# A change to a kernel

A Trainium2 kernel in Tile for eight cores. Each change is traced through the code before it is run; then its result is given, and at the end why.

## The inputs

From the reference program:

~~~python
D_MODEL = 1024
BATCH = 1
SEQ = 1024
DEPTH = 1
GRID_W = 64
N_HEADS_A = 8
HEAD_DIM = 64
W_ATTN = N_HEADS_A * HEAD_DIM
WIN_H = 8
WIN_W = 16
N_BLOCKS_B = 8
BLOCK_W = 64
W_LRU = N_BLOCKS_B * BLOCK_W
CONV_W = 4
C_LRU = 8.0
SPLITS = (W_ATTN, W_ATTN, W_ATTN, W_ATTN, W_LRU, W_LRU, D_MODEL, D_MODEL)
D_IN = sum(SPLITS)
ALPHA = (2 * DEPTH) ** 0.25
BETA = (8 * DEPTH) ** -0.25
LN_EPS = 1e-5
kernel_name = "hybrid_natten_rglru_deepnorm_encoder"
_drawn_inputs = setup_float32
def setup_float32(seed: int = 0) -> dict:
    key = jax.random.key(0)
    ks = jax.random.split(key, 16)
    f32 = jnp.float32
    D = D_MODEL
    x = jax.random.normal(ks[0], (BATCH, SEQ, D), f32)
    emb_ln_g = 1.0 + 0.01 * jax.random.normal(ks[1], (D,), f32)
    emb_ln_b = 0.01 * jax.random.normal(ks[2], (D,), f32)
    w_in = jax.random.normal(ks[3], (DEPTH, D, D_IN), f32) * D ** -0.5
    rpb = 0.1 * jax.random.normal(ks[4], (DEPTH, N_HEADS_A, 2 * WIN_H - 1, 2 * WIN_W - 1), f32)
    conv_w = jax.random.normal(ks[5], (DEPTH, CONV_W, W_LRU), f32) * CONV_W ** -0.5
    conv_b = 0.01 * jax.random.normal(ks[6], (DEPTH, W_LRU), f32)
    lru_gate_w = jax.random.normal(ks[7], (DEPTH, 2, 2, N_BLOCKS_B, BLOCK_W, BLOCK_W), f32) * BLOCK_W ** -0.5
    lru_gate_b = 0.01 * jax.random.normal(ks[8], (DEPTH, 2, 2, N_BLOCKS_B, BLOCK_W), f32)
    a_c = jax.random.uniform(ks[9], (DEPTH, 2, W_LRU), f32, 0.9, 0.999)
    a_base = a_c ** (1.0 / C_LRU)
    lru_lambda = jnp.log(a_base) - jnp.log1p(-a_base)
    w_branch_attn = jax.random.normal(ks[10], (DEPTH, W_ATTN, D), f32) * (W_ATTN ** -0.5) * BETA
    w_branch_lru = jax.random.normal(ks[11], (DEPTH, W_LRU, D), f32) * (W_LRU ** -0.5) * BETA
    b_merge = 0.01 * jax.random.normal(ks[12], (DEPTH, 2, D), f32)
    w_out = jax.random.normal(ks[13], (DEPTH, D, D), f32) * (D ** -0.5) * BETA
    ln_g = 1.0 + 0.01 * jax.random.normal(ks[14], (DEPTH, D), f32)
    ln_b = 0.01 * jax.random.normal(ks[15], (DEPTH, D), f32)
    return {"x": x, "emb_ln_g": emb_ln_g, "emb_ln_b": emb_ln_b, "w_in": w_in, "rpb": rpb,
            "conv_w": conv_w, "conv_b": conv_b, "lru_gate_w": lru_gate_w, "lru_gate_b": lru_gate_b,
            "lru_lambda": lru_lambda, "w_branch_attn": w_branch_attn, "w_branch_lru": w_branch_lru,
            "b_merge": b_merge, "w_out": w_out, "ln_g": ln_g, "ln_b": ln_b}
def setup_float32(seed=0):
    import zlib
    import numpy as np
    out = dict(_drawn_inputs(seed))
    spreads = {}
    factors = {'emb_ln_g': 5.257,
     'emb_ln_b': 4.091,
     'rpb': 8.0,
     'conv_b': 5.943,
     'lru_gate_b': 64.0,
     'w_branch_attn': 3.997,
     'b_merge': 35.963,
     'ln_g': 33.115,
     'ln_b': 32.956}
    for name, (base, spread) in spreads.items():
        noise = np.random.default_rng([zlib.crc32(name.encode()), seed]).standard_normal(out[name].shape)
        drawn = base * np.exp(spread * noise) if base else spread * noise
        out[name] = __import__('jax').numpy.asarray(drawn.astype(out[name].dtype))
    for name, factor in factors.items():
        out[name] = (out[name] * factor).astype(out[name].dtype)
    return out
def setup_inputs():
    return {k: jnp.asarray(v).astype(jnp.bfloat16) for k, v in setup_float32(0).items()}
~~~

## The kernel

This version passes the check below.

~~~python
import contextlib
import math
import ml_dtypes
import numpy as np
import concourse.bass as bass
import concourse.tile as tile
from concourse import mybir
from concourse.replica_groups import get_cc_xor_peer_info
F32 = mybir.dt.float32
BF = mybir.dt.bfloat16
ACT = mybir.ActivationFunctionType
OP = mybir.AluOpType
AX = mybir.AxisListType
ALPHA = 2.0 ** 0.25
EPS = 1e-5
BIG = -(2.0 ** 20)
S8 = ("core_a", "core_b", "hbm")
GROUPS = [list(range(8))]
def input_shard_spec():
    return {
        "rpb": (None, S8, None, None),
        "conv_w": (None, None, S8),
        "conv_b": (None, S8),
        "lru_gate_w": (None, None, None, S8, None, None),
        "lru_gate_b": (None, None, None, S8, None),
        "lru_lambda": (None, None, S8),
    }
def _mask_tables():
    rows, cols = 16, 64
    rs = np.clip(np.arange(rows) - 4, 0, 8)
    cs = np.clip(np.arange(cols) - 8, 0, 48)
    q = np.zeros((64, rows, cols), np.float32)
    k = np.zeros((64, rows, cols), np.float32)
    for a in range(9):
        q[a] = (rs == a)[:, None]
        kr = np.arange(rows)
        k[a] = np.where((kr >= a) & (kr < a + 8), 0.0, BIG)[:, None]
    for a in range(49):
        q[9 + a] = (cs == a)[None, :]
        kc = np.arange(cols)
        k[9 + a] = np.where((kc >= a) & (kc < a + 16), 0.0, BIG)[None, :]
    q = q.reshape(64, 2, 8, 4, 16)[:, :, ::-1, :, ::-1].transpose(0, 1, 3, 2, 4)
    return np.ascontiguousarray(q.reshape(64, 1024)).astype(ml_dtypes.bfloat16), k.reshape(64, 1024).astype(ml_dtypes.bfloat16)
def _route(arm, r, xor):
    p = get_cc_xor_peer_info(arm.logical, xor)
    return r ^ xor, p.peer_pid, p.peer_routing_id, p.peer_dma_mask
def _split_masks(routes):
    far = [i for i, t in enumerate(routes) if t[3] != 0xFFFF]
    near = [i for i, t in enumerate(routes) if t[3] == 0xFFFF]
    used = 0
    masks = [0] * len(routes)
    for i in far + near:
        n = 0
        for e in range(16):
            if n < 2 and (routes[i][3] >> e) & 1 and not (used >> e) & 1:
                masks[i] |= 1 << e
                used |= 1 << e
                n += 1
        assert n == 2
    return masks
def _ap(t, offset, dims):
    return bass.AP(t, offset, dims)
def kernel(tc, ins, outs):
    nc = tc.nc
    out = outs[0]
    x = ins["x"]
    w_in = ins["w_in"]
    ET = mybir.EngineType
    def hd(a):
        return a.tensor if isinstance(a, bass.AP) else a
    qm_np, km_np = _mask_tables()
    bf = ml_dtypes.bfloat16
    ident_d = nc.inline_tensor(np.eye(128).astype(bf), name="ident_c")
    qm_d = nc.inline_tensor(qm_np, name="qmask_c")
    km_d = nc.inline_tensor(km_np, name="kmask_c")
    sel = np.zeros((128, 2, 128), np.float32)
    sel[4:6, 0] = 1.0
    sel[64:128, 1, 0:64] = np.eye(64)
    sel_d = nc.inline_tensor(sel.reshape(128, 256).astype(bf), name="sel_c")
    pid = {}
    with contextlib.ExitStack() as es:
        cp = es.enter_context(tc.sbuf_pool(name="const", bufs=1))
        wk = es.enter_context(tc.sbuf_pool(name="work", bufs=2))
        wk4 = es.enter_context(tc.sbuf_pool(name="work4", bufs=4))
        pm = es.enter_context(tc.psum_pool(name="pmm", bufs=4))
        pt = es.enter_context(tc.psum_pool(name="ptr", bufs=3))
        pv = es.enter_context(tc.psum_pool(name="ppv", bufs=1))
        dp = es.enter_context(tc.tile_pool(name="dram", bufs=1, space=bass.MemoryType.DRAM))
        es.enter_context(tc.manual_schedule(engines={ET.PE, ET.Activation, ET.SP, ET.DVE}))
        def T(name, shape, dt=BF):
            return cp.tile(shape, dt, name=name)
        xall = T("xall", [128, 8, 1024])
        wr = T("wr", [128, 3, 8, 128])
        BASES = [2560, 2048, 512, 1024, 0, 1536]
        ident2 = T("ident2", [128, 128])
        ident = ident2[:, :]
        vecs = T("vecs", [32, 128])
        selt = T("selt", [128, 2, 128])
        def xload(t0, n):
            nc.sync.dma_start(xall[:, t0:t0 + n, :], x[0, t0 * 128:(t0 + n) * 128, :].rearrange("(i p) f -> p i f", p=128))
        def wslice(j):
            nc.sync.dma_start(wr[:, j // 2, :, 64 * (j % 2):64 * (j % 2) + 64], w_in[0].rearrange("(k p) c -> p k c", p=128)[:, :, bass.ds(pid["sp"] * 64 + BASES[j], 64)])
        xo = T("xo", [128, 1024])
        PAD = 160
        rpad = dp.tile([1, PAD * 2 + 465], BF, name="rpad")
        rph = ins["rpb"][0, 0].rearrange("a b -> (a b)").unsqueeze(0)
        rt = rpad[:, :]
        nc.sync.dma_start(ident2[:], ident_d[:, :])
        xload(0, 2)
        nc.sync.dma_start(vecs[0:8, :], ins["emb_ln_g"][:].rearrange("(k p) -> k p", p=128))
        nc.sync.dma_start(vecs[8:16, :], ins["emb_ln_b"][:].rearrange("(k p) -> k p", p=128))
        nc.sync.dma_start(vecs[16:32, :], ins["b_merge"][0].rearrange("t (k p) -> (t k) p", p=128))
        xload(2, 2)
        pid["sp"] = nc.sync.partition_id()
        for j in range(2):
            wslice(j)
        nc.sync.dma_start(xo[:], x[0, bass.ds(pid["sp"] * 128, 128), :])
        for j in range(2, 4):
            wslice(j)
        nc.sync.dma_start(selt[:], sel_d[:, :].rearrange("p (a b) -> p a b", a=2))
        for t in (4, 6):
            xload(t, 2)
        for j in range(4, 6):
            wslice(j)
        nc.sync.dma_start(rpad[:, PAD:PAD + 465], rph)
        nc.sync.dma_start(_ap(rt.tensor, rt.offset + 0, [[PAD + 465, 2], [1, PAD]]), _ap(rph.tensor, rph.offset, [[0, 2], [1, PAD]]))
        nc.scalar.preload_act_table_set("natural_log_exp_and_others")
        warm = T("warm", [128, 512])
        nc.vector.memset(warm[:], 0.0)
        epsc = T("epsc", [128, 4], F32)
        for c, val in enumerate((EPS, EPS / (ALPHA * ALPHA), 1e-30, math.log(0.5))):
            nc.vector.memset(epsc[:, c:c + 1], val)
        u2 = T("u2", [128, 1027])
        nc.gpsimd.memset(u2[:, 0:2], 0.0)
        nc.gpsimd.memset(u2[:, 1024:1027], 0.0)
        gw = T("gw", [128, 2, 128])
        nc.gpsimd.memset(gw[:], 0.0)
        bz = T("bz", [128, 8, 2])
        cw = T("cw", [128, 4])
        for d in range(2):
            nc.gpsimd.dma_start(cw[64 * d:64 * d + 64], _ap(hd(ins["conv_w"]), 0, [[1, 64], [64, 4]]), allow_slow_non_contiguous=True)
        lam = T("lam", [128, 1])
        nc.gpsimd.dma_start(lam[:], ins["lru_lambda"][0].rearrange("a c -> (a c)").unsqueeze(1))
        cb = T("cb", [128, 1])
        nc.gpsimd.dma_start(cb[:], _ap(hd(ins["conv_b"]), 0, [[0, 2], [1, 64], [1, 1]]), allow_slow_non_contiguous=True)
        gb = T("gb", [128, 2])
        qT = T("qT", [128, 1024])
        kT = T("kT", [128, 1024])
        def warmup(n):
            ps = pm.tile([128, 512], F32, name="mm")
            for _ in range(n):
                nc.tensor.matmul(ps[:], warm[:, 0:128], warm[:], start=True, stop=True)
        warmup(10)
        vT = T("vT", [128, 32], F32)
        vB = T("vB", [128, 16])
        hb = T("hb", [128, 16], F32)
        def vec_prep():
            vps = pm.tile([128, 32], BF, name="mm")
            nc.tensor.transpose(vps[:], vecs[:], ident[0:32, 0:32])
            nc.vector.tensor_copy(vB[:], vps[:, 0:16])
            nc.vector.tensor_copy(bz[:], vps[:, 0:16].rearrange("p (a k) -> p k a", a=2))
            nc.vector.tensor_copy(vT[:], vps[:])
            nc.vector.tensor_scalar(hb[:], vps[:, 16:32], 0.5, None, OP.mult)
        wrow = T("wrow", [128, 3, 128])
        wcol = T("wcol", [128, 3, 128])
        nc.gpsimd.memset(wcol[:], 0.0)
        def sums(cs):
            c0, n = cs[0], len(cs)
            ps = pm.tile([128, n, 2], F32, name="mm")
            for c in cs:
                for k in range(8):
                    nc.tensor.matmul(ps[:, c - c0, :], wr[:, c, k, :], bz[:, k, :], start=(k == 0), stop=(k == 7))
            cs_ = slice(c0, c0 + n)
            nc.vector.tensor_scalar(wcol[:, cs_, 0:2], ps[:, :, 0:1].broadcast_to([128, n, 2]), -1.0, None, OP.mult)
            nc.vector.scalar_tensor_tensor(wcol[:, cs_, 2:3], ps[:, :, 0:1], -1.0, wcol[:, cs_, 0:1], OP.mult, OP.subtract)
            nc.vector.tensor_copy(wcol[:, cs_, 3:4], ps[:, :, 1:2])
        stp = {}
        def sums_t_mm(cs):
            stp[cs[0]] = pm.tile([128, len(cs), 128], BF, name="mm")
            for c in cs:
                nc.tensor.transpose(stp[cs[0]][:, c - cs[0], :], wcol[:, c, :], ident)
        def sums_t_ev(cs):
            nc.vector.tensor_copy(wrow[:, cs[0]:cs[0] + len(cs), :], stp[cs[0]][:])
        xT = T("xT", [128, 8, 1024])
        mvs = T("mvs", [128, 2], F32)
        rstd = T("rstd", [128, 1], F32)
        cols = T("cols", [128, 128])
        rowo = T("rowo", [32, 128])
        rows6 = T("rows6", [128, 1024])
        nc.gpsimd.memset(cols[:], 0.0)
        nc.gpsimd.memset(rows6[32:64, :], 0.0)
        nc.gpsimd.memset(rows6[64:128, :], 0.0)
        rsb = T("rsb", [128, 1024], F32)
        def stats_a():
            st = wk.tile([128, 2, 6], F32, name="st")
            for c in range(2):
                nc.vector.bn_stats(st[:, c, :], xo[:, c * 512:(c + 1) * 512])
            nc.vector.bn_aggr(mvs[:], st[:].rearrange("p a b -> p (a b)"))
            lv = wk.tile([128, 1], F32, name="lv")
            nc.scalar.activation(lv[:], mvs[:, 1:2], ACT.Ln, bias=epsc[:, 0:1])
            nc.scalar.activation(rstd[:], lv[:], ACT.Exp, scale=-0.5)
            nc.scalar.activation(cols[:, 3:4], lv[:], ACT.Exp, scale=0.5)
            nc.vector.tensor_copy(cols[:, 0:3:2], mvs[:, 0:1].broadcast_to([128, 2]))
            nc.vector.tensor_tensor(cols[:, 1:2], mvs[:, 0:1], cols[:, 0:1], OP.subtract)
        def stats_b():
            nc.vector.tensor_copy(cols[:, 4:5], rstd[:])
            nc.vector.tensor_tensor(cols[:, 5:6], rstd[:], cols[:, 4:5], OP.subtract)
            nc.vector.scalar_tensor_tensor(mvs[:, 1:2], mvs[:, 0:1], -1.0, rstd[:], OP.mult, OP.mult)
        def stats_send():
            ps = pm.tile([128, 128], BF, name="mm")
            nc.tensor.transpose(ps[:], cols[:], ident)
            nc.vector.tensor_copy(rowo[:], ps[0:32, :])
            with tc.collective(replica_groups=GROUPS, shared_outs=[rows6[0:32, :]], sems=1) as cc:
                (recv,) = cc.sems
                for arm in tc.SwitchCoreId([ET.Pool], n=128):
                    r = arm.logical % 8
                    routes = [_route(arm, r, xr) for xr in range(8)]
                    masks = _split_masks(routes)
                    cc.remote_dma_fused([
                        bass.RemoteDMATransfer(dma_engine_mask=m, src=rowo[:],
                                               dst=bass.Dst(rows6[0:32, r * 128:(r + 1) * 128], rid=rid, pnc=pnc, write_sem=recv.sem))
                        for (dst, pnc, rid, _), m in zip(routes, masks)])
                cc.wait_inc(recv, 16, acquire=[rows6[0:32, :]])
        ho = T("ho", [128, 8, 128])
        xn = T("xn", [128, 1024])
        def own_norm():
            nc.vector.tensor_scalar(xn[:], xo[:], rstd[:], mvs[:, 1:2], OP.mult, OP.add)
        def own_tr():
            tp = pm.tile([128, 8, 128], BF, name="mm")
            for k in range(8):
                nc.tensor.transpose(tp[:, k, :], xn[:, k * 128:(k + 1) * 128], ident)
            return tp
        def own_ev(tp, ks):
            for k in ks:
                nc.vector.tensor_scalar(ho[:, k, :], tp[:, k, :], vT[:, k:k + 1], vT[:, 8 + k:9 + k], OP.mult, OP.add)
        rbp = {}
        def row_bc_mm(hf):
            rbp[hf] = pm.tile([128, 512], F32, name="mm")
            nc.tensor.matmul(rbp[hf][:], selt[:, 0, :], rows6[:, HS[hf]], start=True, stop=True)
        def row_bc_ev(hf):
            nc.scalar.activation(rsb[:, HS[hf]], rbp[hf][:], ACT.Copy)
        HS = [slice(0, 512), slice(512, 1024)]
        def tr_tiles():
            return [pt.tile([128, 2, 512], BF, name="tr") for _ in range(3)] + [pv.tile([128, 2, 512], BF, name="pv")]
        def tr_mm(trs, hf, kk, pr):
            for k2 in range(2):
                k = 2 * kk + k2
                for i in (2 * pr, 2 * pr + 1):
                    nc.tensor.transpose(trs[kk][:, k2, i * 128:(i + 1) * 128], xall[:, 4 * hf + i, k * 128:(k + 1) * 128], ident)
        def tr_ev(trs, hf, k, act):
            tr = trs[k // 2]
            if act:
                nc.scalar.activation(xT[:, k, HS[hf]], tr[:, k % 2, :], ACT.Copy, scale=vT[:, k:k + 1])
            else:
                nc.vector.tensor_scalar(xT[:, k, HS[hf]], tr[:, k % 2, :], vT[:, k:k + 1], None, OP.mult)
        def proj(hf, c, ps=None, ks=range(8)):
            if ps is None:
                ps = pm.tile([128, 512], F32, name="mm")
            for k in ks:
                nc.tensor.matmul(ps[:], wr[:, c, k, :], xT[:, k, HS[hf]], start=(k == 0), stop=False)
            return ps
        def proj_end(ps, hf, c):
            nc.tensor.matmul(ps[:], wrow[:, c, :], rows6[:, HS[hf]], start=False, stop=True)
        K0 = [0, 8, 24, 32]
        zb = T("zb", [64, 1024])
        szb = T("szb", [64, 1024])
        za = T("za", [128, 1024])
        sza = T("sza", [128, 1024])
        vN = T("vN", [128, 1024])
        vTt = T("vTt", [128, 4, 16, 32])
        def ev_u2(ps, hf):
            sl = HS[hf]
            nc.vector.tensor_tensor(u2[0:64, 2 + hf * 512:2 + hf * 512 + 512], ps[64:128, :], rsb[64:128, sl], OP.mult)
            nc.scalar.activation(u2[64:128, 1 + hf * 512:1 + hf * 512 + 512], u2[0:64, 2 + hf * 512:2 + hf * 512 + 512], ACT.Copy)
        def ev_zb(ps, hf):
            sl = HS[hf]
            nc.vector.tensor_tensor(zb[:, sl], ps[0:64, :], rsb[0:64, sl], OP.mult)
            nc.scalar.activation(szb[:, sl], zb[:, sl], ACT.Tanh, scale=0.5)
            nc.gpsimd.tensor_tensor(szb[:, sl], szb[:, sl], zb[:, sl], OP.mult)
            nc.gpsimd.tensor_tensor(szb[:, sl], szb[:, sl], zb[:, sl], OP.add)
        def ev_k(ps, hf):
            sl = HS[hf]
            nc.vector.scalar_tensor_tensor(kT[0:64, sl], ps[0:64, :], 0.125, rsb[0:64, sl], OP.mult, OP.mult)
        def ev_v(ps, hf):
            sl = HS[hf]
            nc.vector.scalar_tensor_tensor(vN[64:128, sl], ps[64:128, :], 0.25 / ALPHA, rsb[64:128, sl], OP.mult, OP.mult)
            vn3 = vN[:, :].rearrange("p (r c) -> p r c", c=64)
            for g in range(4):
                nc.gpsimd.tensor_copy(vTt[64:128, g, 8 * hf:8 * hf + 8, :], vn3[64:128, 8 * hf:8 * hf + 8, K0[g]:K0[g] + 32])
        def ev_q(ps, hf):
            sl = HS[hf]
            src = ps[0:64, :].rearrange("p (r g c) -> p r g c", g=4, c=16)[:, ::-1, :, ::-1]
            rsv = rsb[0:64, sl].rearrange("p (r g c) -> p r g c", g=4, c=16)[:, ::-1, :, ::-1]
            dst = qT[0:64, sl].rearrange("p (g r c) -> p r g c", g=4, c=16)
            nc.vector.tensor_tensor(dst, src, rsv, OP.mult)
        def ev_za(ps, hf):
            sl = HS[hf]
            nc.vector.tensor_tensor(za[64:128, sl], ps[64:128, :], rsb[64:128, sl], OP.mult)
        def silu_a(hf):
            sl = HS[hf]
            nc.scalar.activation(sza[64:128, sl], za[64:128, sl], ACT.Tanh, scale=0.5)
        def silu_m(hf):
            sl = HS[hf]
            nc.gpsimd.tensor_tensor(sza[64:128, sl], sza[64:128, sl], za[64:128, sl], OP.mult)
            nc.gpsimd.tensor_tensor(sza[64:128, sl], sza[64:128, sl], za[64:128, sl], OP.add)
        lsm = T("lsm", [128, 6], F32)
        gbh = T("gbh", [128, 2], F32)
        cbf = T("cbf", [128, 1], F32)
        dg = T("dg", [128, 2, 2, 64])
        def lru_consts_act():
            nc.scalar.activation(lsm[:, 0:1], lam[:], ACT.Abs)
            nc.scalar.activation(lsm[:, 1:2], lsm[:, 0:1], ACT.Exp, scale=-1.0)
            nc.scalar.activation(lsm[:, 2:3], lsm[:, 1:2], ACT.Ln, bias=1.0)
        def lru_consts():
            nc.vector.tensor_scalar(lsm[:, 3:4], lam[:], -1.0, 0.0, OP.mult, OP.max)
            nc.vector.tensor_tensor(lsm[:, 3:4], lsm[:, 3:4], lsm[:, 2:3], OP.add)
            nc.vector.tensor_scalar(lsm[:, 4:5], lsm[:, 3:4], -4.0, None, OP.mult)
            nc.vector.tensor_scalar(lsm[:, 5:6], lsm[:, 3:4], 4.0, None, OP.mult)
            nc.vector.tensor_scalar(gbh[:], gb[:], 0.5, None, OP.mult)
            nc.vector.tensor_copy(cbf[:], cb[:])
            for d in range(2):
                bc = [64, 2, 2, 64]
                nc.gpsimd.tensor_tensor(dg[64 * d:64 * d + 64], ident[64 * d:64 * d + 64, 64 * d:64 * d + 64].unsqueeze(1).unsqueeze(1).broadcast_to(bc),
                                        cw[64 * d:64 * d + 64, d:4:2].unsqueeze(2).unsqueeze(3).broadcast_to(bc), OP.mult)
        uc = T("uc", [128, 1024])
        tr_ = T("th_r", [128, 1024], F32)
        ti = T("th_i", [128, 1024], F32)
        la = T("la", [128, 1024], F32)
        lq = T("lq", [128, 1024], F32)
        lm = T("lm", [128, 1024], F32)
        hh = T("hh", [128, 1024])
        hl = T("hl", [128, 1], F32)
        def lru_conv(hf):
            ps = pt.tile([128, 512], F32, name="tr")
            for j in range(2):
                nc.tensor.matmul(ps[:], dg[:, j, :, :].rearrange("p a b -> p (a b)"), u2[:, hf * 512 + 2 * j:hf * 512 + 2 * j + 512], start=(j == 0), stop=(j == 1))
            nc.scalar.activation(uc[0:64, HS[hf]], ps[0:64, :], ACT.Identity, bias=cbf[0:64, :])
            nc.scalar.activation(uc[64:128, HS[1 - hf]], ps[64:128, ::-1], ACT.Identity, bias=cbf[64:128, :])
        def lru_gate(c, g, dst):
            ps = pt.tile([128, 512], F32, name="tr")
            nc.tensor.matmul(ps[:], gw[:, g, :], uc[:, HS[c]], start=True, stop=True)
            nc.scalar.activation(dst[:, HS[c]], ps[:], ACT.Tanh, scale=0.5, bias=gbh[:, g:g + 1])
        def lru_b(c):
            sl = HS[c]
            nc.scalar.activation(la[:, sl], tr_[:, sl], ACT.Exp, scale=lsm[:, 4:5], bias=lsm[:, 4:5])
            nc.scalar.activation(lq[:, sl], tr_[:, sl], ACT.Tanh, scale=lsm[:, 5:6], bias=lsm[:, 5:6])
            nc.gpsimd.tensor_tensor(lm[:, sl], la[:, sl], la[:, sl], OP.mult)
        def lru_i(c):
            sl = HS[c]
            nc.vector.scalar_tensor_tensor(ti[:, sl], ti[:, sl], 1.0, uc[:, sl], OP.add, OP.mult)
        def lru_m(c):
            sl = HS[c]
            nc.vector.scalar_tensor_tensor(lm[:, sl], lm[:, sl], 1.0, lq[:, sl], OP.add, OP.mult)
        def lru_sq(c):
            sl = HS[c]
            nc.scalar.activation(lm[:, sl], lm[:, sl], ACT.Ln, bias=epsc[:, 2:3])
            nc.scalar.activation(lm[:, sl], lm[:, sl], ACT.Exp, scale=0.5, bias=epsc[:, 3:4])
        def lru_x(c):
            sl = HS[c]
            if c == 0:
                nc.gpsimd.memset(lm[:, 0:1], 0.5)
            nc.gpsimd.tensor_tensor(ti[:, sl], ti[:, sl], lm[:, sl], OP.mult)
        def lru_scan(c):
            sl = HS[c]
            init = 0.0 if c == 0 else hl[:, 0:1]
            nc.vector.tensor_tensor_scan(hh[:, sl], la[:, sl], ti[:, sl], init, OP.mult, OP.add)
            if c == 0:
                nc.vector.tensor_copy(hl[:], hh[:, 511:512])
        yt = T("yt", [128, 1024])
        def lru_y(hf):
            sl = HS[hf]
            ps = pm.tile([128, 512], F32, name="mm")
            nc.tensor.matmul(ps[:], ident, hh[:, sl], start=True, stop=False)
            nc.tensor.matmul(ps[:], selt[:, 1, :], hh[:, HS[1 - hf]][:, ::-1], start=False, stop=True)
            nc.vector.scalar_tensor_tensor(yt[0:64, sl], ps[0:64, :], 0.25 / ALPHA, szb[:, sl], OP.mult, OP.mult)
        KIND = [0, 1, 1, 2]
        bias = T("bias", [128, 6, 384])
        ub = dp.tile([3, 16, 23 * 32], BF, name="ub")
        def late_small_loads():
            q = nc.gpsimd
            for d in range(2):
                q.dma_start(gb[64 * d:64 * d + 64], _ap(hd(ins["lru_gate_b"]), 128 * d, [[1, 64], [64, 2]]), allow_slow_non_contiguous=True)
            for d in range(2):
                q.dma_start(gw[64 * d:64 * d + 64, :, 64 * d:64 * d + 64],
                            ins["lru_gate_w"][0, d, :, 0].rearrange("g d e -> d g e"))
        wg = T("wg", [128, 8, 2048])
        wb = T("wb", [128, 4, 1024])
        wa = T("wa", [128, 4, 1024])
        wo = T("wo", [128, 8, 1024])
        lngb = T("lngb", [128, 2, 1024])
        def bulk_loads():
            q = nc.sync
            q.dma_start(qT[64:128, :], qm_d[:, :])
            q.dma_start(kT[64:128, :], km_d[:, :])
            ut = ub[:, :, :]
            for s in range(3):
                q.dma_start(ub[s].rearrange("p (r j) -> p r j", j=32),
                            _ap(rt.tensor, rt.offset + PAD - 4 * 31 - 8 * s, [[1, 16], [31, 23], [1, 32]]))
            def wgl(c):
                q.dma_start(wg[:, :, c * 512:(c + 1) * 512],
                            w_in[0].rearrange("(k p) c -> p k c", p=128)[:, :, 3072 + c * 512:3072 + (c + 1) * 512])
            wgl(0)
            for R in range(2):
                for s in range(3):
                    q.dma_start(bias[:, R * 3 + s, :],
                                _ap(ut.tensor, ut.offset + s * 16 * 736 + (4 - 4 * R) * 32, [[32, 8], [736, 16], [1, 384]]))
            for c in range(1, 4):
                wgl(c)
            q.dma_start(wb[:], ins["w_branch_lru"][0].rearrange("(j p) n -> p j n", p=128))
            q.dma_start(wa[:], ins["w_branch_attn"][0].rearrange("(j p) n -> p j n", p=128))
            q.dma_start(wo[:], ins["w_out"][0].rearrange("(k p) n -> p k n", p=128))
            q.dma_start(lngb[:, 0, :], _ap(hd(ins["ln_g"]), 0, [[0, 128], [1, 1024]]))
            q.dma_start(lngb[:, 1, :], _ap(hd(ins["ln_b"]), 0, [[0, 128], [1, 1024]]))
        va = T("va", [128, 4, 4, 128])
        nc.gpsimd.memset(va[:, :, :, 0:64], 0.0)
        k3 = kT[:, :].rearrange("p (r c) -> p r c", c=64)
        z3 = sza[:, :].rearrange("p (r c) -> p r c", c=64)
        y3 = yt[:, :].rearrange("p (r c) -> p r c", c=64)
        def v_tr():
            vps2 = pt.tile([128, 4, 4, 64], BF, name="tr")
            for rc in range(4):
                for g in range(4):
                    nc.tensor.transpose(vps2[:, rc, g, :], vTt[64:128, g, 4 * rc:4 * rc + 4, :].rearrange("p r c -> p (r c)"), ident[64:128, 64:128])
            nc.vector.tensor_copy(va[:, :, :, 64:128], vps2[:])
        def att_s(R, g):
            ps = pm.tile([128, 384], F32, name="mm")
            qs = slice(R * 512 + g * 128, R * 512 + g * 128 + 128)
            nc.tensor.matmul(ps[:], qT[:, qs], k3[:, 4 * R:4 * R + 12, K0[g]:K0[g] + 32], start=True, stop=False)
            nc.tensor.matmul(ps[:], ident, bias[:, R * 3 + KIND[g], :], start=False, stop=True)
            mx = wk4.tile([128, 1], F32, name="mx")
            nc.vector.tensor_reduce(mx[:], ps[:], AX.X, OP.max, negate=True)
            p = wk4.tile([128, 384], BF, name="p")
            sm = wk4.tile([128, 1], F32, name="sm")
            nc.scalar.activation(p[:], ps[:], ACT.Exp, bias=mx[:], accum_out=sm[:])
            return p, sm
        def att_n(pair):
            p, sm = pair
            rv = wk4.tile([128, 1], F32, name="rv")
            nc.vector.reciprocal(rv[:], sm[:])
            nc.vector.tensor_scalar(p[:], p[:], rv[:], None, OP.mult)
            return p
        def att_t(R, g, p, act=False):
            tp = pt.tile([128, 3, 128], BF, name="tr")
            for c in range(3):
                nc.tensor.transpose(tp[:, c, :], p[:, c * 128:(c + 1) * 128], ident)
            pT = wk4.tile([128, 3, 128], BF, name="pT")
            if act:
                nc.scalar.activation(pT[:], tp[:], ACT.Copy)
            else:
                nc.vector.tensor_copy(pT[:], tp[:])
            return pT
        def att_v(R, g, pT, po):
            for c in range(3):
                nc.tensor.matmul(po[:, g, :], va[:, R + c, g, :], pT[:, c, :], start=(c == 0), stop=(c == 2))
        def att_out(R, po):
            nc.vector.tensor_tensor(y3[64:128, 8 * R:8 * R + 8, :].rearrange("p r (g c) -> p g r c", c=16),
                                    po[64:128, :, ::-1].rearrange("p g (r c) -> p g r c", c=16),
                                    z3[64:128, 8 * R:8 * R + 8, :].rearrange("p r (g c) -> p g r c", c=16), OP.mult)
        sg = T("sg", [128, 16, 128])
        gps = {}
        def gate_mm(mc):
            if mc % 4 == 0:
                gps[mc // 4] = pt.tile([128, 4, 128], F32, name="tr") if mc // 4 == 1 else pm.tile([128, 4, 128], F32, name="mm")
            ps = gps[mc // 4]
            for k in range(8):
                nc.tensor.matmul(ps[:, mc % 4, :], wg[:, k, mc * 128:(mc + 1) * 128], ho[:, k, :], start=(k == 0), stop=(k == 7))
        def gate_act(b4):
            for m in range(4):
                mc = b4 * 4 + m
                nc.scalar.activation(sg[:, mc, :], gps[b4][:, m, :], ACT.Tanh, scale=0.5, bias=hb[:, mc:mc + 1])
        ybr = T("ybr", [128, 4, 128])
        yar = T("yar", [128, 4, 128])
        def send(cc, src, p0, dst_t, ranks, sem):
            for arm in tc.SwitchCoreId([ET.Pool], n=128):
                r = arm.logical % 8
                routes = [_route(arm, r, xr) for xr in range(8)]
                masks = _split_masks(routes)
                cc.remote_dma_fused([
                    bass.RemoteDMATransfer(dma_engine_mask=m, src=src[p0:p0 + 64, d * 128:(d + 1) * 128],
                                           dst=bass.Dst(dst_t[64 * (r % 2):64 * (r % 2) + 64, r // 2, :], rid=rid, pnc=pnc, write_sem=sem.sem))
                    for (d, pnc, rid, _), m in zip(routes, masks) if d in ranks])
        bps = {}
        def branch_b(hb2):
            pb = pt.tile([128, 4, 128], F32, name="tr")
            for m in range(4):
                mc = hb2 * 4 + m
                for j in range(4):
                    nc.tensor.matmul(pb[:, m, :], wb[:, j, mc * 128:(mc + 1) * 128], ybr[:, j, :], start=(j == 0), stop=(j == 3))
            bps[hb2] = pb
        mT = T("mT", [128, 8, 128])
        aps = {}
        def branch_a(hb2):
            pa = pt.tile([128, 4, 128], F32, name="tr")
            for m in range(4):
                mc = hb2 * 4 + m
                for j in range(4):
                    nc.tensor.matmul(pa[:, m, :], wa[:, j, mc * 128:(mc + 1) * 128], yar[:, j, :], start=(j == 0), stop=(j == 3))
            t1 = cp.tile([128, 4, 128], F32, name=f"t1_{hb2}")
            nc.vector.scalar_tensor_tensor(t1[:], sg[:, hb2 * 4:hb2 * 4 + 4, :], 1.0, pa[:], OP.add, OP.mult)
            aps[hb2] = t1
        def branch_m(hb2):
            t2 = wk.tile([128, 4, 128], F32, name="t2")
            nc.vector.scalar_tensor_tensor(t2[:], sg[:, 8 + hb2 * 4:12 + hb2 * 4, :], 1.0, bps[hb2][:], OP.add, OP.mult)
            nc.vector.tensor_tensor(mT[:, hb2 * 4:hb2 * 4 + 4, :], t2[:], aps[hb2][:], OP.add)
        trs = tr_tiles()
        for kk in range(4):
            tr_mm(trs, 0, kk, 0)
        vec_prep()
        warmup(3)
        late_small_loads()
        bulk_loads()
        for kk in range(4):
            tr_mm(trs, 0, kk, 1)
        for k in (0, 1, 4, 5):
            tr_ev(trs, 0, k, False)
        for k in (2, 3, 6, 7):
            tr_ev(trs, 0, k, True)
        stats_a()
        pz0 = proj(0, 0)
        stats_b()
        pk0 = proj(0, 1, None, range(6))
        stats_send()
        proj(0, 1, pk0, range(6, 8))
        own_norm()
        lru_consts_act()
        nc.scalar.preload_act_table_set("exp_and_others")
        sums([0, 1])
        trs = tr_tiles()
        for pr in range(2):
            for kk in range(4):
                tr_mm(trs, 1, kk, pr)
        sums_t_mm([0, 1])
        row_bc_mm(0)
        for k in (2, 3):
            tr_ev(trs, 1, k, True)
        row_bc_ev(0)
        for k in (0, 1):
            tr_ev(trs, 1, k, False)
        sums_t_ev([0, 1])
        for k in (4, 5, 6, 7):
            tr_ev(trs, 1, k, False)
        pz1 = proj(1, 0, None, range(4))
        proj_end(pz0, 0, 0)
        proj_end(pk0, 0, 1)
        row_bc_mm(1)
        row_bc_ev(1)
        proj(1, 0, pz1, range(4, 8))
        proj_end(pz1, 1, 0)
        ev_u2(pz0, 0)
        ev_zb(pz0, 0)
        sums([2])
        ev_u2(pz1, 1)
        ev_zb(pz1, 1)
        pq0 = proj(0, 2, None, range(4))
        sums_t_mm([2])
        sums_t_ev([2])
        proj(0, 2, pq0, range(4, 8))
        proj_end(pq0, 0, 2)
        lru_consts()
        ev_k(pk0, 0)
        ev_v(pk0, 0)
        lru_conv(0)
        lru_conv(1)
        ev_q(pq0, 0)
        ev_za(pq0, 0)
        op_ = own_tr()
        own_ev(op_, range(8))
        pk1 = proj(1, 1)
        proj_end(pk1, 1, 1)
        ev_k(pk1, 1)
        tiles = [(R, g) for R in range(2) for g in range(4)]
        ps_, pts, pns = {}, {}, {}
        lru_gate(0, 0, tr_)
        lru_gate(0, 1, ti)
        lru_gate(1, 0, tr_)
        ps_[0] = att_s(*tiles[0])
        lru_gate(1, 1, ti)
        ev_v(pk1, 1)
        pq1 = proj(1, 2, None, range(4))
        ps_[1] = att_s(*tiles[1])
        pns[0] = att_n(ps_[0])
        lru_i(0)
        proj(1, 2, pq1, range(4, 8))
        proj_end(pq1, 1, 2)
        ps_[2] = att_s(*tiles[2])
        lru_b(0)
        v_tr()
        ev_q(pq1, 1)
        pos_ = [pv.tile([128, 4, 128], F32, name="pv"), None]
        with tc.collective(replica_groups=GROUPS, shared_outs=[ybr[:], yar[:]], sems=2) as cc:
            sb_, sa_ = cc.sems
            for i in range(8):
                if i + 1 < 8:
                    pns[i + 1] = att_n(ps_[i + 1])
                pts[i] = att_t(*tiles[i], pns[i])
                if i == 0:
                    ev_za(pq1, 1)
                if i + 3 < 8:
                    ps_[i + 3] = att_s(*tiles[i + 3])
                if i > 0:
                    att_v(*tiles[i - 1], pts[i - 1], pos_[tiles[i - 1][0]])
                if i == 0:
                    lru_b(1)
                    lru_i(1)
                elif i == 1:
                    silu_a(0)
                    silu_a(1)
                    silu_m(0)
                    nc.scalar.preload_act_table_set("natural_log_exp_and_others")
                    lru_m(0)
                elif i == 2:
                    lru_sq(0)
                    lru_m(1)
                elif i == 3:
                    lru_sq(1)
                    lru_x(0)
                    silu_m(1)
                elif i == 4:
                    lru_x(1)
                    nc.scalar.preload_act_table_set("exp_and_others")
                    att_out(0, pos_[0])
                    send(cc, yt, 64, yar, range(0, 4), sa_)
                    pos_[1] = pv.tile([128, 4, 128], F32, name="pv")
                elif i == 5:
                    gate_act(0)
                elif i == 6:
                    lru_scan(0)
                gate_mm(i)
            att_v(*tiles[7], pts[7], pos_[1])
            att_out(1, pos_[1])
            send(cc, yt, 64, yar, range(4, 8), sa_)
            lru_scan(1)
            gate_act(1)
            for mc in range(8, 12):
                gate_mm(mc)
            lru_y(0)
            lru_y(1)
            send(cc, yt, 0, ybr, range(8), sb_)
            for mc in range(12, 16):
                gate_mm(mc)
            gate_act(2)
            gate_act(3)
            cc.wait_inc(sa_, 16, acquire=[yar[:]])
            cc.wait_inc(sb_, 16, acquire=[ybr[:]])
            branch_a(0)
            branch_a(1)
            branch_b(0)
            branch_m(0)
            branch_b(1)
            branch_m(1)
        nc.scalar.preload_act_table_set("natural_log_exp_and_others")
        fin = T("fin", [128, 1024])
        st2 = T("st2", [128, 3, 6], F32)
        parts = [(0, 512), (512, 768), (768, 1024)]
        pos = [pm.tile([128, c1 - c0], F32, name="mm") for c0, c1 in parts]
        for pi, (c0, c1) in enumerate(parts):
            for kc in range(c0 // 128, c1 // 128):
                nc.tensor.matmul(pos[pi][:, kc * 128 - c0:kc * 128 - c0 + 128], ho[:, kc, :], ident, start=(kc * 128 == c0), stop=False, skip_group_check=True)
        for kh in range(2):
            for pi, (c0, c1) in enumerate(parts):
                for k in range(4 * kh, 4 * kh + 4):
                    nc.tensor.matmul(pos[pi][:], mT[:, k, :], wo[:, k, c0:c1], start=False, stop=(k == 7), skip_group_check=True)
        for pi in range(3):
            nc.vector.bn_stats(st2[:, pi, :], pos[pi][:])
        mv2 = T("mv2", [128, 2], F32)
        nc.vector.bn_aggr(mv2[:], st2[:].rearrange("p a b -> p (a b)"))
        rs2 = T("rs2", [128, 1], F32)
        nmr = T("nmr", [128, 1], F32)
        tn = T("tn", [128, 512], F32)
        t1b = T("t1b", [128, 512])
        nc.scalar.activation(rs2[:], mv2[:, 1:2], ACT.Ln, bias=epsc[:, 1:2])
        nc.scalar.activation(rs2[:], rs2[:], ACT.Exp, scale=-0.5)
        for n in range(2):
            sl = slice(256 * n, 256 * n + 256)
            nc.vector.scalar_tensor_tensor(tn[:, sl], pos[0][:, sl], mv2[:, 0:1], lngb[:, 0, sl], OP.subtract, OP.mult)
            if n == 0:
                nc.vector.scalar_tensor_tensor(nmr[:], mv2[:, 0:1], -1.0, rs2[:], OP.mult, OP.mult)
            nc.vector.scalar_tensor_tensor(fin[:, sl], tn[:, sl], rs2[:], lngb[:, 1, sl], OP.mult, OP.add)
        for pi in (1, 2):
            nc.scalar.activation(t1b[:, 256 * (pi - 1):256 * pi], pos[pi][:], ACT.Identity, scale=rs2[:], bias=nmr[:])
        nc.vector.tensor_tensor(t1b[:], t1b[:], lngb[:, 0, HS[1]], OP.mult)
        nc.vector.tensor_tensor(fin[:, HS[1]], t1b[:], lngb[:, 1, HS[1]], OP.add)
        ga = xall
        FS = [slice(0, 256), slice(256, 512), slice(512, 1024)]
        with tc.collective(replica_groups=GROUPS, shared_outs=[ga[:]], sems=6) as cc:
            for arm in tc.SwitchCoreId([mybir.EngineType.Pool], n=128):
                r = arm.logical % 8
                if r == 0:
                    cc.wait_entry_barrier(synchronizes=[ga[:]])
                    for n in range(3):
                        cc.wait_inc(cc.sems[2 * n], 3 * 16, acquire=[ga[:, 1:4, FS[n]]])
                        cc.wait_inc(cc.sems[2 * n + 1], 4 * 8, acquire=[ga[:, 4:8, FS[n]]])
                else:
                    _, pnc, rid, mask = _route(arm, r, r)
                    for n in range(3):
                        cc.remote_dma(ga[:, r, FS[n]], fin[:, FS[n]], remote_sem=cc.sems[2 * n + (r >= 4)], pid=pnc, routing_id=rid, dma_engine_mask=mask)
        o3 = out[0].rearrange("(r p) f -> p r f", p=128)
        for arm in tc.SwitchCoreId([mybir.EngineType.SP], n=128):
            if arm.logical % 8 == 0:
                for n in range(3):
                    nc.sync.dma_start(o3[:, 0, FS[n]], fin[:, FS[n]])
                    nc.sync.dma_start(o3[:, 1:4, FS[n]], ga[:, 1:4, FS[n]])
                    nc.sync.dma_start(o3[:, 4:8, FS[n]], ga[:, 4:8, FS[n]])
~~~

## The check

Each version is built for the chip and then run in the instruction-level simulator with its race detector on. The run must end, and the outputs must be finite and agree with the reference within bounds. A version can fail by a data race, a semaphore race, a deadlock, NaN or inf, wrong values, a read of memory that it has not written, or a refusal by the build. The simulator fills memory that was never written with NaN and refuses most reads of bytes that still belong to an earlier tile. Tile gives a tile its slot at its first write; tiles of one tag take their slots in the order in which the code first writes them, while other ready work may be reordered; a deadlock over slots is found when the kernel is built.

## Change 1, to the kernel above

~~~diff
--- before.py
+++ after.py
@@ -353,8 +353,7 @@
             nc.vector.scalar_tensor_tensor(lm[:, sl], lm[:, sl], 1.0, lq[:, sl], OP.add, OP.mult)
         def lru_sq(c):
             sl = HS[c]
-            nc.scalar.activation(lm[:, sl], lm[:, sl], ACT.Ln, bias=epsc[:, 2:3])
-            nc.scalar.activation(lm[:, sl], lm[:, sl], ACT.Exp, scale=0.5, bias=epsc[:, 3:4])
+            nc.scalar.activation(lm[:, sl], lm[:, sl], ACT.Sqrt, scale=0.25)
         def lru_x(c):
             sl = HS[c]
             if c == 0:
@@ -530,16 +529,16 @@
             for kk in range(4):
                 tr_mm(trs, 1, kk, pr)
         sums_t_mm([0, 1])
-        row_bc_mm(0)
         for k in (2, 3):
             tr_ev(trs, 1, k, True)
-        row_bc_ev(0)
         for k in (0, 1):
             tr_ev(trs, 1, k, False)
+        pz1 = proj(1, 0, None, range(4))
         sums_t_ev([0, 1])
         for k in (4, 5, 6, 7):
             tr_ev(trs, 1, k, False)
-        pz1 = proj(1, 0, None, range(4))
+        row_bc_mm(0)
+        row_bc_ev(0)
         proj_end(pz0, 0, 0)
         proj_end(pk0, 0, 1)
         row_bc_mm(1)
@@ -548,6 +547,7 @@
         proj_end(pz1, 1, 0)
         ev_u2(pz0, 0)
         ev_zb(pz0, 0)
+        ev_k(pk0, 0)
         sums([2])
         ev_u2(pz1, 1)
         ev_zb(pz1, 1)
@@ -557,14 +557,13 @@
         proj(0, 2, pq0, range(4, 8))
         proj_end(pq0, 0, 2)
         lru_consts()
-        ev_k(pk0, 0)
         ev_v(pk0, 0)
         lru_conv(0)
         lru_conv(1)
         ev_q(pq0, 0)
         ev_za(pq0, 0)
         op_ = own_tr()
-        own_ev(op_, range(8))
+        own_ev(op_, range(4))
         pk1 = proj(1, 1)
         proj_end(pk1, 1, 1)
         ev_k(pk1, 1)
@@ -576,6 +575,7 @@
         ps_[0] = att_s(*tiles[0])
         lru_gate(1, 1, ti)
         ev_v(pk1, 1)
+        own_ev(op_, range(4, 8))
         pq1 = proj(1, 2, None, range(4))
         ps_[1] = att_s(*tiles[1])
         pns[0] = att_n(ps_[0])
@@ -601,28 +601,27 @@
                     att_v(*tiles[i - 1], pts[i - 1], pos_[tiles[i - 1][0]])
                 if i == 0:
                     lru_b(1)
-                    lru_i(1)
                 elif i == 1:
                     silu_a(0)
                     silu_a(1)
                     silu_m(0)
-                    nc.scalar.preload_act_table_set("natural_log_exp_and_others")
+                    lru_i(1)
+                elif i == 2:
                     lru_m(0)
-                elif i == 2:
+                    silu_m(1)
+                elif i == 3:
+                    lru_m(1)
+                elif i == 4:
+                    gate_act(0)
+                    nc.scalar.preload_act_table_set("sqrt_and_others")
                     lru_sq(0)
-                    lru_m(1)
-                elif i == 3:
                     lru_sq(1)
                     lru_x(0)
-                    silu_m(1)
-                elif i == 4:
                     lru_x(1)
                     nc.scalar.preload_act_table_set("exp_and_others")
                     att_out(0, pos_[0])
                     send(cc, yt, 64, yar, range(0, 4), sa_)
                     pos_[1] = pv.tile([128, 4, 128], F32, name="pv")
-                elif i == 5:
-                    gate_act(0)
                 elif i == 6:
                     lru_scan(0)
                 gate_mm(i)
~~~

### Trace

1. The diff in order.
- `lru_sq`: Ln and Exp on `lm` become one `ACT.Sqrt, scale=0.25`.
- Second half of the transposes: `pz1 = proj(1, 0, None, range(4))` moves ahead of `sums_t_ev` and `row_bc_mm(0)`/`row_bc_ev(0)` (tag "mm", 4 slots).
- `ev_k(pk0, 0)` moves up (`kT`, `rsb`).
- `own_ev` splits into 0..3 and 4..7 (`op_`, "mm").
- Loop: `lru_i(1)`, `lru_m`, `silu_m(1)`, `lru_sq`, `lru_x(0)` and `gate_act(0)` change trips, and the table preloads change.

2. Sqrt values. The old pair gives exp(0.5·ln(lm+1e-30)+ln 0.5) = 0.5·sqrt(lm); the new line gives sqrt(0.25·lm), the same. Can `lm` be negative? `la` = exp(-x), `lq` = tanh(x), x = s·(th_r+1), with s four times a softplus, so s > 0. `lru_m` forms (e^(-2x)+1)·tanh(x) = 1-e^(-2x). With th_r ≥ -1, the product s·th_r is at least -s, so x ≥ 0 and `lm` ≥ 0. A zero gives 0 rather than needing the 1e-30. For column 0, `lru_x(0)` still overwrites `lm[:, 0:1]` with 0.5 afterwards. The operands are fp32 SBUF, legal on ScalarE.

3. Tables. Does an activation run under the wrong set? On trip 4, ACT issues `att_s(7)`'s Exp, then `gate_act(0)`'s Tanh, then loads `sqrt_and_others`, two Sqrt calls, then `exp_and_others`. `att_t` evacuates on DVE because `act=False`. Trips 1 to 3 use only Exp and Tanh, both in `exp_and_others` by the Trainium skill's ScalarE activation page, which also names `sqrt_and_others`. The later Ln has its own preload.

4. "mm" slots around `pz1`. Live: `pz0` and `pk0`. The `stats_send` tile is freed by the copy to `rowo`, and the `sums([0, 1])` tile by its `wcol` evictions. `stp[0]` takes the first freed slot and `pz1` the second: 4 live. `row_bc_mm(0)` then needs a fifth. Does this lock? DVE runs `tr_ev` 0, 1, then `sums_t_ev`, which reads only transposes already issued on PE before `pz1`. It frees `stp`, and `rbp[0]` enters. `row_bc_ev(0)` on ACT frees it for `rbp[1]`. No DVE step waits on `row_bc_mm(0)` before that release.

5. Data for the early `pz1`: it reads `xT` k 0..3 of half 1. k = 2, 3 are written on ACT and 0, 1 on DVE, both ahead in code order. k 4..7 are evicted before the second `proj(1, 0, pz1, range(4, 8))`. `proj_end(pz0, 0, 0)` needs `wrow` columns 0 and 1, filled by `sums_t_ev` before it. `rsb` half 0 is written before `ev_u2(pz0, 0)`.

6. `ev_k(pk0, 0)` comes after `proj_end(pk0, 0, 1)` and reads rows 0:64 of a finished group and `rsb[0:64]`. `pk0` stays held until `ev_v(pk0, 0)`, as it was, so `pq0` and `sums([2])` have the slots of `pz0`, `rbp[1]` and `pz1`.

7. `own_ev` split. Holding `op_` longer: live are `op_`, `pk1`, `ps_[0]`, then `pq1`, four. `ps_[1]` needs one back. DVE order is `ev_k(pk1, 1)`, the maximum of tile 0, `ev_v(pk1, 1)`, `own_ev(4..8)`; none reads `pq1` or `ps_[1]`, so `pk1` and `op_` are both released. The first reader of `ho` is `gate_mm(0)`, after all eight k.

8. `gate_act(0)` on trip 4 reads `gps[0]` m = 0..3, written by `gate_mm(0)` to `gate_mm(3)` on trips 0..3. The tile frees earlier than before. `gate_mm(4)` opens `gps[1]` in tag "tr" afterwards.

9. Recurrence order. `lru_i(1)` on trip 1 follows both half-1 gates. `lru_m(0)` on trip 2 and `lru_m(1)` on trip 3 follow the Pool squares of `lru_b`. Sqrt on trip 4 follows both; `lru_x(0)`, `lru_x(1)` follow Sqrt; `lru_scan(0)` on trip 6 follows them. `silu_m(1)` on trip 2 follows `silu_a(1)`.

10. A cycle across engines on trip 4? ACT waits for PE's `gate_mm(3)` and DVE's `lru_m(1)`. Pool waits for ACT, then `send` waits for `att_out(0)`, which needs `att_v` of tile 3 and `silu_m(0)`. PE's `att_s(7)` needs a slot freed by an Exp issued on an earlier trip. No arrow returns. The increments into `sa_` and `sb_` are untouched: still four ranks, four ranks, then eight.

11. Forecast: a pass. The riskiest access is `row_bc_mm(0)` wanting a slot with four tiles live, closed by `sums_t_ev([0, 1])` now standing before it. The remaining doubt is small numerical or builder behaviour around Sqrt.

Verdict before the run: it passes the check (chance of passing: 90 in 100).

### Result

The version passed the check.

## Why change 1 passed

A near version read memory that it had not written, or went out of bounds:

~~~text
concourse.bass_interp.WorkerFailure: Worker process crashed during simulation: 1 (exit code 1), 2 (exit code 1), 3 (exit code 1), 4 (exit code 1), 5 (exit code 1), 6 (exit code 1), 7 (exit code 1), 8 (exit code 1)
Worker 1 raised RuntimeError: Attempt to read data for sbuf tensor xT_184 (id: 28) accessed memory that's uninitialized
(The other workers' errors are in this exception's `raised`, and on stderr.)
~~~

From that version to this one:

~~~diff
--- before.py
+++ after.py
@@ -530,9 +530,9 @@
                 tr_mm(trs, 1, kk, pr)
         sums_t_mm([0, 1])
-        pz1 = proj(1, 0, None, range(4))
         for k in (2, 3):
             tr_ev(trs, 1, k, True)
         for k in (0, 1):
             tr_ev(trs, 1, k, False)
+        pz1 = proj(1, 0, None, range(4))
         sums_t_ev([0, 1])
         for k in (4, 5, 6, 7):
~~~

The place most easily broken is the new position of `pz1 = proj(1, 0, None, range(4))`. Its matmuls read `xT[:, k, HS[1]]` for k = 0 to 3, that is, columns 512 to 1023. The only earlier writers of those bytes are the half-1 evictions: `tr_ev(trs, 1, k, True)` for k = 2 and 3 on ScalarE, and `tr_ev(trs, 1, k, False)` for k = 0 and 1 on VectorE. The half-0 evictions fill other columns, and `tr_mm` writes only PSUM.

In this version both eviction loops stand in the code before `pz1`, so each matmul has a write to depend on. The later `proj(1, 0, pz1, range(4, 8))` likewise follows the eviction of k = 4 to 7.

The near version put the same line directly after `sums_t_mm([0, 1])`, ahead of those loops. No write of the bytes existed yet for the read to wait for, and its run stopped with "accessed memory that's uninitialized" on `xT_184`. The only line that differs is that one, so its position is the cause; the message does not name the reading instruction, which is likely the first matmul of `pz1`.

The deciding rule, from the code and confirmed by the message, is that a read waits only for writes placed before it in the code. In the kernel before the change, `pz1` stood after all eight half-1 evictions.

The trace in hindsight. The forecast was right. Step 5 decided it: it names the writers of k = 2, 3 on ACT and 0, 1 on DVE and places both ahead of `pz1`, which is exactly what the near version lacked. Step 11 ranked the slot of `row_bc_mm(0)` as the riskiest access, while the near run shows the `xT` read to be the sharper edge. One detail of step 5 is false: `proj_end(pz0, 0, 0)` reads only `wrow[:, 0, :]`, since c is 0, and `proj_end(pk0, 0, 1)` is the one that reads index 1; `sums_t_ev([0, 1])` fills both before either, so the verdict is unaffected. The recount holds four "mm" tiles in step 4 (`pz0`, `pk0`, `stp[0]`, `pz1`) and four in step 7 (`op_`, `pk1`, `ps_[0]`, `pq1`). The pass settles the Sqrt doubt for the simulator and the test's inputs; a run on a chip is not run.

To carry over. When a partial `proj` is moved earlier among the evictions that fill `xT`, list the exact k and half it reads and check that every `tr_ev` writing them stands before it in the code.
